# A change to a kernel

A Trainium2 kernel in Tile. Each change is traced through the code before it is run; then its result is given, and at the end why.

## The inputs

From the reference program:

~~~python
D_MODEL = 1024
BATCH = 1
SEQ = 512
DEPTH = 2
MLA_HEADS = 8
MLA_NOPE = 64
MLA_ROPE = 32
MLA_V = 64
Q_LORA = 384
KV_LORA = 256
ROPE_BASE = 10000.0
DSA_HEADS = 8
DSA_DIM = 64
IDX_HEADS = 8
IDX_DIM = 32
TOPK_MAX = 256
D_MIX = MLA_HEADS * MLA_V + DSA_HEADS * DSA_DIM
N_EXPERTS = 16
N_GROUPS = 4
EXPERTS_PER_GROUP = N_EXPERTS // N_GROUPS
TOP_K_EXPERTS = 2
GROUP_SCORE_K = 2
D_FF_EXPERT = 512
ALPHA = (2.0 * DEPTH) ** 0.25
BETA = (8.0 * DEPTH) ** -0.25
Q_BLOCK = 128
LN_EPS = 1e-5
RMS_EPS = 1e-6
SPLIT_SIZES = (Q_LORA, KV_LORA, MLA_ROPE, DSA_HEADS * DSA_DIM, DSA_DIM, DSA_DIM,
               IDX_HEADS * IDX_DIM, IDX_DIM, IDX_HEADS)
SPLIT_POINTS = tuple(int(v) for v in np.cumsum(SPLIT_SIZES)[:-1])
IN_COLS = int(sum(SPLIT_SIZES))
DSA_V_START = int(sum(SPLIT_SIZES[:5]))
kernel_name = 'hybrid_mla_dsa_grouped_moe_deepnorm'
_drawn_inputs = setup_inputs
def setup_inputs(seed: int = 0) -> dict:
    key = jax.random.key(seed)
    ks = jax.random.split(key, 20)
    f32 = jnp.float32
    nrm = lambda k, shape, s: jax.random.normal(k, shape, f32) * s
    col_scale = np.ones((IN_COLS,), np.float32)
    col_scale[DSA_V_START:DSA_V_START + DSA_DIM] = BETA
    w_in = nrm(ks[1], (DEPTH, D_MODEL, IN_COLS), D_MODEL ** -0.5) * jnp.asarray(col_scale)
    return {
        'x': jax.random.normal(ks[0], (BATCH, SEQ, D_MODEL), f32),
        'w_in': w_in,
        'q_norm_g': 1.0 + nrm(ks[2], (DEPTH, Q_LORA), 0.02),
        'w_q_up': nrm(ks[3], (DEPTH, Q_LORA, MLA_HEADS * (MLA_NOPE + MLA_ROPE)), Q_LORA ** -0.5),
        'kv_norm_g': 1.0 + nrm(ks[4], (DEPTH, KV_LORA), 0.02),
        'w_uk': nrm(ks[5], (DEPTH, KV_LORA, MLA_HEADS * MLA_NOPE), KV_LORA ** -0.5),
        'w_uv': nrm(ks[6], (DEPTH, KV_LORA, MLA_HEADS * MLA_V), BETA * KV_LORA ** -0.5),
        'w_o': nrm(ks[7], (DEPTH, D_MIX, D_MODEL), BETA * D_MIX ** -0.5),
        'ln1_g': 1.0 + nrm(ks[8], (DEPTH, D_MODEL), 0.02),
        'ln1_b': nrm(ks[9], (DEPTH, D_MODEL), 0.02),
        'router_w': nrm(ks[10], (D_MODEL, N_EXPERTS), D_MODEL ** -0.5),
        'router_bias': nrm(ks[11], (N_EXPERTS,), 0.01),
        'w_gate': nrm(ks[12], (DEPTH, N_EXPERTS, D_MODEL, D_FF_EXPERT), BETA * D_MODEL ** -0.5),
        'w_up': nrm(ks[13], (DEPTH, N_EXPERTS, D_MODEL, D_FF_EXPERT), BETA * D_MODEL ** -0.5),
        'w_down': nrm(ks[14], (DEPTH, N_EXPERTS, D_FF_EXPERT, D_MODEL), BETA * D_FF_EXPERT ** -0.5),
        'ln2_g': 1.0 + nrm(ks[15], (DEPTH, D_MODEL), 0.02),
        'ln2_b': nrm(ks[16], (DEPTH, D_MODEL), 0.02),
    }
def setup_inputs(seed=0):
    import zlib
    import numpy as np
    out = dict(_drawn_inputs(seed))
    spreads = {}
    factors = {'q_norm_g': 8.0, 'kv_norm_g': 8.0, 'router_bias': 3.895}
    for name, (base, spread) in spreads.items():
        noise = np.random.default_rng([zlib.crc32(name.encode()), seed]).standard_normal(out[name].shape)
        drawn = base * np.exp(spread * noise) if base else spread * noise
        out[name] = __import__('jax').numpy.asarray(drawn.astype(out[name].dtype))
    for name, factor in factors.items():
        out[name] = (out[name] * factor).astype(out[name].dtype)
    return out
~~~

## The kernel

This version passes the check below. Parts that the changes do not touch are left out, as marked.

~~~python
import numpy as np
from contextlib import ExitStack
import concourse.bass as bass
import concourse.tile as tile
from concourse import mybir
from concourse._compat import with_exitstack
F32 = mybir.dt.float32
BF = mybir.dt.bfloat16
F16 = mybir.dt.float16
F32R = mybir.dt.float32r
I32 = mybir.dt.int32
AF = mybir.ActivationFunctionType
OP = mybir.AluOpType
AX = mybir.AxisListType
L, T, D = 2, 512, 1024
NT = T // 128
NE, FF = 16, 512
ALPHA = (2.0 * L) ** 0.25
CAP = 128
BIG = 1e30
NU4, NX1, NU5, NBIG, NHL = 9, 4, 3, 12, 4
POOL_EVERY = 4
LOWER = 1500
NJ = 3
LATE = NE - NJ
QAT = 0
LAG = 2
AHEAD = 5
HEADS = "m0 m1d0 m2d1 m3d2 d3"
SC_MLA = 96.0 ** -0.5
SC_IDX = 32.0 ** -0.5
SC_IW = 8.0 ** -0.5
T_S, T_IQ, T_DKV, T_KVA, T_QA, T_DQ = 0, 1, 3, 4, 6, 9
N_COLT = 13
_C = {}
# ... lines 36 to 40 left out
NCONST = _off
NKEEP = _C["rkr"][0]
def make_rows():
    t = np.arange(128)[:, None] + 128 * np.arange(NT)[None, :] - 512
    rows = np.stack([t, 2 * t], axis=1)[..., None].repeat(NE, -1).reshape(128, 2 * NT * NE)
    return np.concatenate([rows, np.broadcast_to(np.arange(128)[None, :] + 1, (128, 128))], axis=1)
def make_consts():
    c = np.zeros((128, NCONST), np.float32)
    def put(name, a):
        o, w = _C[name]
        c[:, o:o + w] = a
# ... lines 52 to 59 left out
    put("gw", np.broadcast_to(np.tile(4.0 - np.arange(4), 4)[None], (128, 16)))
# ... lines 61 to 63 left out
def make_angles():
    half = 16
    inv = (np.float32(10000.0) ** (-np.arange(half, dtype=np.float32) / np.float32(half))).astype(np.float32)
    ang = (np.arange(T, dtype=np.float32)[None, :] * inv[:, None]).astype(np.float32)
    cos = np.cos(ang).astype(np.float32)
    sin = np.sin(ang).astype(np.float32)
    cos2 = np.concatenate([cos, cos])
    sin2 = np.concatenate([-sin, sin])
    base = np.arange(128)[:, None] - (np.arange(512)[None, :] - 384)
    parts = (np.concatenate([cos2, sin2, cos2, sin2]), np.where(base >= 0, 0.0, BIG).astype(mybir.dt.np(BF)),
             base.astype(np.float16))
    return np.concatenate([np.ascontiguousarray(a).view(np.float32) for a in parts], axis=1)
@with_exitstack
def block_kernel(ctx, tc, xT0, x0, win, wqk, wuv, wo, gvec, lnp, rw, rb, wgu, wdn, consts, angles, stripd, rowsd, out):
    nc = tc.nc
    PS = bass.MemoryType.PSUM
    cst = ctx.enter_context(tc.tile_pool(name="cst", bufs=1))
    big = ctx.enter_context(tc.tile_pool(name="big", bufs=NBIG))
    hlp = ctx.enter_context(tc.tile_pool(name="hlp", bufs=NHL))
    sl = ctx.enter_context(tc.tile_pool(name="sl", bufs=1))
    sm = ctx.enter_context(tc.tile_pool(name="sm", bufs=2))
    psp = ctx.enter_context(tc.tile_pool(name="psp", bufs=1, space=PS))
    drm = ctx.enter_context(tc.tile_pool(name="drm", bufs=1, space=bass.MemoryType.DRAM))
    cn = cst.tile([128, NKEEP], F32, name="cn")
    strip = cst.tile([128, 256], BF, name="strip")
    gv = cst.tile([128, L, 21], F32, name="gv")
    rwt = cst.tile([128, 8, NE], F32, name="rwt")
    rbt = cst.tile([128, NE], F32, name="rbt")
    rvs = cst.tile([128, 2 * NT * NE + 128], F16, name="rvs")
    rv = rvs[:, :2 * NT * NE].rearrange("p (c m) -> p c m", c=2)
    slot = rvs[:, 2 * NT * NE:]
    def C(name, a=0, b=None):
        o, w = _C[name]
        return cn[:, o + a:o + (w if b is None else b)]
    ident = C("id")
    def load_consts():
        nc.sync.dma_start(gv, gvec)
        nc.sync.dma_start(cn, consts[:, :NKEEP])
        nc.sync.dma_start(strip, stripd)
        nc.sync.dma_start(rwt, rw)
        nc.sync.dma_start(rvs, rowsd)
        nc.sync.dma_start(rbt, bass.AP(tensor=rb.tensor, offset=rb.offset, ap=[[0, 128], [1, NE]]))
        nc.vector.tensor_scalar(rbt, rbt, 0.5, None, op0=OP.add)
    def u4(name, dt=F32):
        return sl.tile([128, 1024], dt, name=name, tag="u4", bufs=NU4)
    def x4(name, dt=F32):
        return sl.tile([128, 1024], dt, name=name, tag="x4", bufs=NX1)
    def u4p(name, dt=F32):
        t = u4(name, dt)
        return t[:, :512], t[:, 512:]
    def x4p(name, dt=F32):
        t = x4(name, dt)
        return t[:, :512], t[:, 512:]
    def u5(name):
        return sl.tile([128, 1280], F32, name=name, tag="u5", bufs=NU5)
    def h2(name, dt=F32):
        return sl.tile([128, 512], dt, name=name, tag="h2", bufs=2)
    def ps(tag):
        return psp.tile([128, 512], F32, name=tag, bufs={"mm": 4, "tr": 2, "pv": 2}[tag])
    def bigt(dt=F32):
        return big.tile([128, 2048], dt, name="big")
    nlo = [0]
    def split(hi, lo, src, eng=None):
        i = nc.scalar.copy(hi, src).ins
        (eng or nc.vector).tensor_sub(lo, src, hi.bitcast(F32))
        return i
    def copy_rows(out, src):
        nc.sync.dma_start(out.bitcast(F32), src.bitcast(F32))
    def granule(raw, g, eng=None):
        if eng is None:
            nlo[0] += 1
            eng = nc.gpsimd if nlo[0] % POOL_EVERY == 0 else nc.vector
        t = hlp.tile([128, 2, 1024], F32R, name="hl")
        split(t[:, 0], t[:, 1], raw[:, g * 1024:(g + 1) * 1024], eng)
        return t[:, 0], t[:, 1]
    mhalf = cst.tile([128, 8], F32, name="mhalf")
    nc.vector.memset(mhalf, -0.5)
    def rsqrt(v, n, tag):
        y = sm.tile([128, n], F32, name=tag + "y")
        return y, nc.gpsimd.tensor_tensor(y, v, mhalf[:, :n], op=OP.pow).ins
    def transpose4(src, c0, tag="tr"):
        p = ps(tag)
        for k in range(4):
            last_T[0] = nc.tensor.transpose(p[:, k * 128:(k + 1) * 128], src[:, c0 + k * 128:c0 + (k + 1) * 128],
                                            ident).ins
        return p
    last_T = [None]
    def warm(n, tile, after):
        with tc.issue_after(after):
            for _ in range(2 * n):
                after = nc.tensor.matmul(tile[:, :256], strip[:, :128], strip, start=True, stop=True).ins
        return after
    last_load, last_mask = [None], [None]
    def ln_param(l, k, r):
        with tc.issue_after(last_load[0]):
            t, a = u4("lnp"), lnp[l, k]
            last_load[0] = nc.sync.dma_start(t, bass.AP(tensor=a.tensor, offset=a.offset, ap=[[0, 128], [1, D]])).ins
            r.append(t)
    xdr = [drm.tile([T, D], F32, name=f"xdr{l}") for l in range(L)]
    ydr = [drm.tile([2 * T, D], F32, name=f"ydr{l}") for l in range(L)]
    iqd = drm.tile([2, 2, 128, 384], F32, name="iqd")
    x1d = drm.tile([T, D], F32, name="x1d")
    def mm3(p, wh, wl, xh, xl, first, last):
        n = len(wh)
        for k in range(n):
            nc.tensor.matmul(p, wh[k], xh[k], start=(first and k == 0), stop=False)
            nc.tensor.matmul(p, wh[k], xl[k], start=False, stop=False)
        for k in range(n):
            nc.tensor.matmul(p, wl[k], xh[k], start=False, stop=(last and k == n - 1))
    def load_win(l, s, wraw):
        w = bigt()
        n = min(2, N_COLT - 2 * s) * 1024
        last_load[0] = nc.sync.dma_start(w[:, :n], win[l, :, 2 * s * 1024:2 * s * 1024 + n]).ins
        wraw[s] = w
    def attention(l, xh, xl, wraw, first, rest, x_dram):
        xh, xl = ([t.rearrange("p (k t) -> p k t", k=4) for t in x] for x in (xh, xl))
        def raw(s):
            for i in range(s + 1):
                if i not in wraw:
                    load_win(l, i, wraw)
            return wraw[s]
        done = {}
        def proj(ct):
            if l and ct == 0:
                raw((3 + AHEAD) // 2)
                for c in range(4):
                    done[c] = ps("mm" if c > 1 else "tr")
# ... lines 191 to 201 left out
            return done.pop(ct)
        def weights(ct, eng=None):
            w = granule(raw(ct // 2), ct % 2, eng or (nc.gpsimd if ct >= 3 else None))
            if ct + AHEAD < N_COLT:
                raw((ct + AHEAD) // 2)
            return w
        def project(p, w, ts, jj=(0, 1, 2), end=2):
            for j in jj:
                for k in range(8):
                    x = (xl if j == 2 else xh)[k // 4][:, k % 4, ts]
                    nc.tensor.matmul(p[:, ts], w[j == 1][:, k * 128:(k + 1) * 128], x, start=(j + k == 0),
                                     stop=(j == end and k == 7))
        ke, ko = x4p("ke")
        at = u4("at")
        acs, acm, adist = at[:, :512], at[:, 512:768].bitcast(BF), at[:, 768:].bitcast(F16)
        rkr = u4("rkr")[:, :NCONST - NKEEP]
        if l:
            with tc.issue_after(last_load[0]):
# ... lines 220 to 225 left out
        S, SR = u4p("S")
        nc.scalar.copy(S, p)
        nc.vector.tensor_mul(SR[64:128], p[64:128], acs[64:128])
        ik4, ikl = u4p("ik", F32R)
        split(ik4[0:32], ikl[0:32], p[0:32])
        for j, k in ((1, ikl), (2, ik4), (3, ikl)):
            copy_rows(ik4[32 * j:32 * (j + 1)], k[0:32])
        iq = [bigt(F32R)[:, :1536].rearrange("p (h t) -> p h t", h=4) for _ in range(2)]
        for i in range(2):
            p = proj(T_IQ + i)
            iqp = u4("iqp", F32R)
            split(iqp[:, :512], iqp[:, 512:], p)
            nc.sync.dma_start(iqd[i].rearrange("j p t -> p j t"),
                              iqp.bitcast(F32).rearrange("p (j t) -> p j t", j=2)[:, :, 128:])
# ... lines 240 to 242 left out
        p = proj(T_DKV)
        dkv, sq2 = u4p("dkv")
        nc.scalar.copy(dkv, p)
        kh, kl = u4p("kk", F32R)
        split(kh[0:64], kl[0:64], p[0:64])
        for k in (kh, kl):
            copy_rows(k[64:128], k[0:64])
# ... lines 250 to 253 left out
        dvt = sm.tile([128, NT, 128], F16, name="oh").rearrange("p a b -> p (a b)").bitcast(F32).rearrange("p (a b) -> p a b", a=NT)
        iwt = sm.tile([128, NT, 8], F32, name="iwt", bufs=1)
# ... lines 256 to 258 left out
        nc.scalar.activation(iwt, p.rearrange("p (a b) -> p a b", a=NT)[:, :, 32:40], AF.Copy, scale=SC_IW)
        DDt = u4("dd")
        DD3 = sm.tile([128, 128], F32, name="dd3", bufs=1)
        DD = [[C("d0")], [DDt[:, 0:256]], [DDt[:, 256:640]], [DDt[:, 640:1024], DD3]]
        kvg = u4p("kvg")
        sqk = u4p("sqk")
        def latents(i):
            p = proj(T_KVA + i)
            nc.scalar.activation(kvg[i], p, AF.Copy, scale=gv[:, l, 3 + i:4 + i])
            nc.scalar.activation(sqk[i], p, AF.Square)
        KVA_AT = ((1,0), (3,0))
        for i in range(1, NT):
            n = 128 * (i + 1)
            acc, work = u4p("aw")
            rel = None
            for h in range(8):
# ... lines 275 to 293 left out
            for _ in range(16):
                m8 = sm.tile([128, 8], F32, name="m8")
# ... lines 296 to 311 left out
        qg = [x4p("qg", F32R) for _ in range(3)]
        sqq = list(u4p("sqq")) + [sq2]
        for i in range(3):
            p = proj(T_QA + i)
# ... lines 316 to 318 left out
            nc.scalar.activation(sqq[i], p, AF.Square)
        wv = u4("wv")
        with tc.issue_after(anchor):
            nc.sync.dma_start(wv, wuv[l])
        wqs = []
        for i in range(2):
            w = bigt()
            last_load[0] = nc.sync.dma_start(w, wqk[l, i]).ins
            wqs.append(w)
        dqs = [bigt(F32R).rearrange("p (a b) -> p a b", a=4) for _ in range(2)]
        vs = bigt().rearrange("p (a b) -> p a b", a=4)
        for i in range(4):
            p = proj(T_DQ + i)
            qh, ql = u4p("dq", F32R)
            nc.scalar.activation(qh, p, AF.Copy, scale=-0.125)
            nc.vector.scalar_tensor_tensor(ql, p, -0.125, qh.bitcast(F32), op0=OP.mult, op1=OP.subtract)
# ... lines 335 to 339 left out
            if i == 0:
# ... lines 341 to 346 left out
                ms = sm.tile([128, 8], F32, name="ms")
# ... lines 348 to 350 left out
            if i == 2:
                bc = []
                dgt = u4("dg")
                for j, f in ((0, 1.0), (1, -SC_MLA)):
                    p = ps("pv")
                    for t in range(NT):
                        dg = dgt[:, j * 512 + t * 128:j * 512 + (t + 1) * 128]
                        nc.vector.tensor_scalar(dg, ident, rs[:, j * 4 + t:j * 4 + t + 1], f, op0=OP.mult, op1=OP.mult)
                        nc.tensor.matmul(p[:, t * 128:(t + 1) * 128], C("ones"), dg, start=True, stop=True)
                    bc.append(p)
        ckt = bigt(F32R)
        ckv = [(ckt[:, 1024 * i:1024 * i + 512], ckt[:, 1024 * i + 512:1024 * (i + 1)]) for i in range(2)]
        for i in range(2):
            nc.vector.tensor_mul(kvg[i], kvg[i], bc[0])
            split(*ckv[i], kvg[i], nc.gpsimd)
        cte, cto = u4p("ct")
        for c, a, b in ((cte, 0, 64), (cto, 64, 0)):
            nc.scalar.copy(c[a:a + 64], bc[1][a:a + 64])
            nc.vector.tensor_mul(c[b:b + 64], acs[b:b + 64], bc[1][b:b + 64])
        zz = u4("zz")
        with tc.issue_after(anchor):
            nc.gpsimd.memset(zz, 0.0)
        nc.sync.dma_start(ydr[l].rearrange("(p a) d -> p a d", a=8), zz[:, None, :].to_broadcast([128, 8, D]))
        wvh, wvl = granule(wv, 0, nc.gpsimd)
        for t in range(NT):
            p = ps("mm")
            xs = [[ckv[k][j][:, t * 128:(t + 1) * 128] for k in range(2)] for j in range(2)]
            ws = [[w[:, 512 * k:512 * (k + 1)] for k in range(2)] for w in (wvh, wvl)]
            mm3(p, *xs, *ws, True, True)
            nc.scalar.copy(vs[:, t, :], p)
        wuk = granule(wqs[0], 0, nc.gpsimd)
        wqu = []
        def wq(h, k):
            j = 3 * h + k
            if j // 8 == len(wqu):
                wqu.append(granule(wqs[(j // 8 + 1) // 2], (j // 8 + 1) % 2, nc.gpsimd))
            return [t[:, j % 8 * 128:(j % 8 + 1) * 128] for t in wqu[j // 8]]
        ch, cl = ([bigt(F32R).rearrange("p (k t) -> p k t", k=8) for _ in range(2)] for _ in range(2))
        pta, ptb = bigt(), bigt()
        PTS = [[(pta, 0), (pta, 512), (pta, 896), (pta, 1152)],
# ... lines 391 to 393 left out
        PO = [0, 128, 384, 768]
        def softmax_T(score, mask):
            pt = [t[:, o:o + 512 - 128 * kb] for kb, (t, o) in enumerate(PTS[npt[0] % 3])]
            npt[0] += 1
            mn = sm.tile([128, NT], F32, name="mn")
            su = sm.tile([128, NT], F32, name="su")
            P = u5("P")
# ... lines 401 to 408 left out
            rc = sm.tile([128, NT], F32, name="rc")
# ... lines 410 to 421 left out
        def pv(*heads):
            for kb in range(NT):
                for p, pt, val, s, _ in heads:
                    nc.tensor.matmul(p[s * 64:(s + 1) * 64, kb * 128:], val(kb), pt[kb],
                                     start=(kb == 0), stop=(kb == NT - 1), skip_group_check=True)
            for p, _, _, s, j in heads:
                seen.append(j)
                for i in range(2 if seen.count(j) == 2 else 0):
                    split(ch[i][:, j, :], cl[i][:, j, :], p[:, 256 * i:256 * (i + 1)])
        seen = []
        qs = {}
        def queries(hp):
            qs[hp] = u4p("q")
            for s in range(2):
                p = ps("mm")
                mm3(p, *zip(*(wq(2 * hp + s, k) for k in range(3))), *zip(*qg), True, True)
                nc.vector.tensor_mul(qs[hp][s], p, cto if s else cte)
        def latent(hp, order):
            p = ps("mm")
            ws = [[w[:, 512 * k + hp * 128:512 * k + (hp + 1) * 128] for k in range(2)] for w in wuk]
            mm3(p, *ws, *zip(*ckv), True, True)
            nc.scalar.copy(ke[0:64], p[0:64])
            nc.scalar.copy(ko[64:128], p[64:128])
# ... lines 445 to 449 left out
                def score(p, i, n):
                    nc.tensor.matmul(p[:, :n], q[:, i * 128:(i + 1) * 128], kk[:, :n], start=True, stop=True)
                pt = softmax_T(score, lambda i, n: acm[:, 384 - 128 * i:])
                yield po, pt, lambda kb, h=h: vs[:, kb, h * 64:(h + 1) * 64], s, hp
        def sparse(hp, order):
            po = ps("pv")
            for s in order:
                h = 2 * hp + s
                def score(p, i, n):
                    q = dqs[hp // 2][:, hp % 2 * 2 + s, i * 128:(i + 1) * 128]
                    n = max(n, 256)
                    nc.tensor.matmul(p[:, :n], q, kh[:, :n], start=True, stop=False)
                    nc.tensor.matmul(p[:, :n], q, kl[:, :n], start=False, stop=True)
                mt = {}
                def mask(i, n):
                    if i % 2 == 0:
                        mt[0] = u4("mh")
                    o = 0 if i % 2 == 0 else 128 * i
                    m = mt[0][:, o:o + n]
# ... lines 469 to 479 left out
        queries(0)
        for order in HEADS.split():
            heads = [(latent if c == "m" else sparse)(int(i), (0, 1) if k == 0 else (1, 0))
                     for k, (c, i) in enumerate(zip(order[::2], order[1::2]))]
            ready = []
            for s in range(2):
                for h in heads:
                    ready.append(next(h))
                    if len(ready) == 2:
                        pv(*ready)
                        ready = []
                if s == QAT and len(qs) < 4:
                    queries(len(qs))
        wos = []
        for i in range(4):
            w = bigt()
            last_load[0] = nc.sync.dma_start(w, wo[l, i]).ins
            wos.append(w)
        ln = []
        for k in range(2):
            ln_param(l, k, ln)
        g, b = ln
        wgb = u4("wgb")[:, :256].rearrange("p (a b c) -> p a b c", a=8, b=2)
        for j in range(2):
            nc.gpsimd.tensor_tensor(wgb[:, :, j, :], rwt,
                                    gv[:, l, 5 + 8 * j:13 + 8 * j][:, :, None].to_broadcast([128, 8, NE]), op=OP.mult)
        p = ps("pv")
        for k in range(8):
            nc.tensor.matmul(p[:, :2 * NE], C("ones"), wgb[:, k], start=(k == 0), stop=(k == 7))
        c01 = sm.tile([128, 2 * NE], F32, name="c01", bufs=1)
        nc.scalar.copy(c01, p[:, :2 * NE])
        R = route_tiles()
        lg = sm.tile([128, NT * NE], F32, name="lg", bufs=1)
        zs = [u4("z") for _ in range(NT)]
        for t in range(2):
            nc.sync.dma_start(zs[t], x_dram[t * 128:(t + 1) * 128, :])
        pre = {("gu", 0): load_gu(l, 0), ("gu", 1): [], ("gu", 2): [], "x1": []}
        gr, pp = {}, {}
        def mix(t, k, ii=(0, 1)):
            if k == 0:
                pp[t] = [ps("mm"), ps("mm")]
            if t % 2 == 0:
                gr[t // 2, k] = granule(wos[k // 2], k % 2)
            wh, wl = gr[t // 2, k]
            xa, xb = (x[t // 2][:, k, t % 2 * 128:(t % 2 + 1) * 128] for x in (ch, cl))
            for x, w, first, last in ((xa, wh, k == 0, False), (xa, wl, False, False), (xb, wh, False, k == 7)):
                for i in ii:
                    R["pe"] = nc.tensor.matmul(pp[t][i], x, w[:, i * 512:(i + 1) * 512], start=first, stop=last).ins
        xts, pls, sums = {}, {}, {}
        def half(t, i):
            if i == 0:
                xts[t], pls[t], sums[t] = u4p("xt"), ps("pv"), sm.tile([128, 2, 6], F32, name="lns")
            zi = zs[t][:, i * 512:(i + 1) * 512]
            nc.vector.scalar_tensor_tensor(zi, zi, ALPHA, pp[t][i], op0=OP.mult, op1=OP.add)
            nc.vector.bn_stats(sums[t][:, i], zi)
            end = t == NT - 1 and i == 1
            if end:
                warm(6, R["warm"], R["pe"])
            p = transpose4(zs[t], 512 * i)
            nc.scalar.copy(xts[t][i], p)
            if end:
                warm(4, R["warm"], last_T[0])
            for k in range(4 * i, 4 * i + 4):
# ... lines 543 to 546 left out
        def norm(t):
            z, lt = zs[t], lg[:, t * NE:(t + 1) * NE]
            x1 = x4("x1")
            pre["x1"].append(x1)
            mv = sm.tile([128, 2], F32, name="lnm")
            nc.vector.bn_aggr(mv, sums[t].rearrange("p a b -> p (a b)"))
            m = mv[:, 0:1]
            v = sm.tile([128, 1], F32, name="lnv")
            i = nc.vector.tensor_scalar(v, mv[:, 1:2], 1e-5, None, op0=OP.add).ins
            rs, R["rs", t] = rsqrt(v, 1, "ln")
            with tc.issue_after(i):
                nc.vector.scalar_tensor_tensor(x1, z, m, g, op0=OP.subtract, op1=OP.mult)
                nc.vector.scalar_tensor_tensor(lt, c01[:, :NE], m, pls[t][:, :NE], op0=OP.mult, op1=OP.subtract)
                i = nc.vector.scalar_tensor_tensor(lt, lt, rs, c01[:, NE:], op0=OP.mult, op1=OP.subtract).ins
            with tc.issue_after(R["rs", t] if t == NT - 1 else i):
                if t < NT - 1:
                    nc.vector.scalar_tensor_tensor(x1, x1, rs, b, op0=OP.mult, op1=OP.add)
                else:
                    nc.scalar.activation(x1, x1, AF.Copy, scale=rs)
                    R["x1"] = nc.gpsimd.tensor_add(x1, x1, b).ins
            (nc.sync if t == NT - 1 else nc.scalar).dma_start(xdr[l][t * 128:(t + 1) * 128, :], x1)
        for s in range(16):
            if s >= LAG:
                t, k = 2 * ((s - LAG) // 8) + 1, (s - LAG) % 8
                mix(t, k)
                if t == 1 and k == 7:
                    half(1, 0)
                    half(1, 1)
                    norm(1)
                    nc.sync.dma_start(zs[3], x_dram[3 * 128:, :])
                    pre["gu", 1] = load_gu(l, 1)
                    pre["xg"] = xg_tile(), xg_tile()
                    route(R, lg, 0, 2)
            t, k = 2 * (s // 8), s % 8
            mix(t, k)
            if k == 7:
                half(t, 0)
                half(t, 1)
                norm(t)
            if t == 0 and k == 7:
                nc.sync.dma_start(zs[2], x_dram[2 * 128:3 * 128, :])
        pre["wd", 0] = load_wd(l, 0)
        pre["gu", 2] = [load_gu(l, 2, j) for j in range(2)]
        R["warm"] = ps("mm")
        for i in range(2):
            for k in range(8 - LAG, 8):
                mix(3, k, (i,))
            half(3, i)
        norm(3)
        route(R, lg, 2, 4)
        return R, pre
    def xg_tile():
        t = u5("xg")[:, :D]
        with tc.issue_after(last_mask[0].ins):
            nc.gpsimd.memset(t, 0.0)
        return t
    def load_gu(l, e, part=None, after=None):
        ws = []
        for k in range(4) if part is None else (part,):
            w = bigt()
            i = nc.sync.dma_start(w, wgu[l, e, :, 2048 * k:2048 * (k + 1)]).ins
            if after is not None:
                tc.add_manual_dep(i, after.name, mybir.DependencyInfo(mybir.DependencyClass.Sync,
                                                                      mybir.DependencyReason.DATA),
                                  reason="small transfers first")
            ws.append(w)
        return ws if part is None else ws[0]
    def load_wd(l, e):
        ws = []
        for k in range(2):
            w = bigt()
            last_load[0] = nc.sync.dma_start(w, wdn[l, e, :, 2048 * k:2048 * (k + 1)]).ins
            ws.append(w)
        return ws
    def route_tiles():
        W = NT * NE
        R = {n: sm.tile([128, W], F32, name="r_" + n, bufs=1) for n in ("pos", "a2", "gm")}
        R["sel"] = sm.tile([128, W], BF, name="r_sel", bufs=1)
        R["gates"] = sm.tile([128, 2 * NT], F32, name="r_gates", bufs=1)
        R["cmi"] = sm.tile([128, 1], I32, name="r_cmi", bufs=1)
        R["rv"] = sm.tile([128, NT * NE], F16, name="r_rv", bufs=1)
        R["scr"] = u4("route")
        R["o"] = 0
        R["y"] = []
        return R
    def route(R, lg, ta, tb):
        n = tb - ta
        W = n * NE
        cs = slice(ta * NE, tb * NE)
        def st(m=W):
            t = R["scr"][:, R["o"]:R["o"] + m]
            R["o"] += m
            return t
        def tok(t):
            return t.rearrange("p (t e) -> p t e", t=n)
        def v4(t):
            return t.rearrange("p (g a b) -> p g a b", a=4, b=4)
        def v16(t):
            return t.rearrange("p (g a) -> p g a", a=16)
        G = 4 * n
# ... lines 647 to 690 left out
    def route_rest(R):
        W = NT * NE
        sel, gm, a2 = R["sel"], R["gm"], R["a2"]
        scr = u4("route2")
        t1, ws = scr[:, :4 * W], scr[:, 4 * W:4 * W + NT]
        def tok(t):
            return t.rearrange("p (t e) -> p t e", t=NT)
# ... lines 698 to 702 left out
        t16 = t1.rearrange("p (g a) -> p g a", a=16)
        nc.vector.tensor_mul(t16, t16, lt)
        nc.vector.reduce_sum(a2, t1.rearrange("p (a b) -> p a b", b=4), axis=AX.X)
        nc.vector.tensor_add(R["rv"], rv[:, 1], a2)
        cmx = scr[:, 4 * W + NT:4 * W + NT + 1]
        nc.vector.reduce_max(cmx, R["pos"], axis=AX.X)
        pm = ps("tr")
        warm(4, R["warm"], nc.tensor.transpose(pm[0:1, 0:128], cmx, ident).ins)
        cm1 = scr[:, 4 * W + NT + 1:4 * W + NT + 2]
        nc.vector.reduce_max(cm1[0:1], pm[0:1, 0:128], axis=AX.X)
        nc.vector.tensor_copy(R["cmi"][0:1], cm1[0:1])
        nc.vector.tensor_scalar(gm, gm, 0.5, 0.5, op0=OP.mult, op1=OP.add)
        nc.vector.tensor_mul(gm, gm, sel)
        nc.vector.reduce_sum(ws, tok(gm), axis=AX.X)
        nc.vector.reciprocal(ws, ws)
        nc.vector.scalar_tensor_tensor(tok(gm), tok(gm), 0.5 / ALPHA, ws[:, :, None].to_broadcast([128, NT, NE]),
                                       op0=OP.mult, op1=OP.mult)
        t2 = scr[:, 5 * W:6 * W]
        nc.vector.tensor_mul(t1[:, :W], gm, a2)
        nc.vector.reduce_sum(R["gates"][:, NT:], tok(t1[:, :W]), axis=AX.X)
        nc.vector.tensor_sub(t2, gm, t1[:, :W])
        nc.vector.reduce_sum(R["gates"][:, :NT], tok(t2), axis=AX.X)
    def silu_mul(h, pg, pu):
        nc.scalar.activation(h, pg, AF.Tanh, scale=0.5)
        nc.vector.scalar_tensor_tensor(h, h, 1.0, pg, op0=OP.add, op1=OP.mult)
        nc.vector.tensor_mul(h, h, pu)
    def ffn_plain(l, e, xg):
        def piece(w, k):
            t = u4("wp")
            nc.sync.dma_start(t, w[l, bass.ds(e, 1), :, k * 1024:(k + 1) * 1024].rearrange("o p m -> p (o m)"))
            return t
        xt = u4p("xt")
        for i in range(2):
            nc.scalar.copy(xt[i], transpose4(xg, 512 * i))
        pg, pu = ps("mm"), ps("mm")
        for k in range(8):
            lhs = xt[k // 4][:, (k % 4) * 128:(k % 4 + 1) * 128]
            w = piece(wgu, k)
            nc.tensor.matmul(pg, lhs, w[:, :FF], start=(k == 0), stop=(k == 7))
            nc.tensor.matmul(pu, lhs, w[:, FF:], start=(k == 0), stop=(k == 7))
        h, hT = u4p("h")
        silu_mul(h, pg, pu)
        nc.scalar.copy(hT, transpose4(h, 0))
        py = [ps("pv"), ps("pv")]
        for k in range(4):
            w = piece(wdn, k)
            for i in range(2):
                nc.tensor.matmul(py[i], hT[:, k * 128:(k + 1) * 128], w[:, i * 512:(i + 1) * 512],
                                 start=(k == 0), stop=(k == 3))
        for i in range(2):
            nc.scalar.copy(xg[:, i * 512:(i + 1) * 512], py[i])
    def experts(l, r, pre):
        scat = []
        st = {}
        def fetch(e):
            oh = sm.tile([128, NT, 128], F16, name="oh")
            pos = r["pos"].rearrange("p (t e) -> p t e", t=NT)[:, :, e:e + 1]
            nc.vector.tensor_tensor(oh, slot[:, None, :].to_broadcast([128, NT, 128]),
                                    pos.to_broadcast([128, NT, 128]), op=OP.is_equal)
            ii = sm.tile([128, 2], I32, name="ii", bufs=6)
            xg = pre["xg"][e % 2]
            st[e] = dict(xg=xg, ii=ii, oh=oh)
            index(e, 0)
            return nc.gpsimd.indirect_dma_start(out=xg, out_offset=None, in_=xdr[l],
                                                in_offset=bass.IndirectOffsetOnAxis(ap=ii[:, 0:1], axis=0),
                                                bounds_check=T - 1, oob_is_err=False).ins
        def index(e, j):
            p = ps("pv")
            for t in range(NT):
                m = (r["rv"] if j else rv[:, 0])[:, t * NE + e:t * NE + e + 1]
                st[e]["pe"] = nc.tensor.matmul(p[:, 0:1], st[e]["oh"][:, t, :], m, start=(t == 0),
                                               stop=(t == NT - 1)).ins
            st[e]["i"] = nc.vector.tensor_scalar(st[e]["ii"][:, j:j + 1], p[:, 0:1], (512.0, 1024.0)[j], None,
                                                 op0=OP.add).ins
        def rows_T(e, i):
            if i == 0:
                st[e]["x"] = u4("xh", F32R), u4("xl", F32R)
            xh, xl = st[e]["x"]
            p = transpose4(st[e]["xg"], 512 * i)
            st[e]["c"] = split(xh[:, i * 512:(i + 1) * 512], xl[:, i * 512:(i + 1) * 512], p)
        def gate_up(e, between):
            xh, xl = st[e]["x"]
            pg, pu = ps("mm"), ps("mm")
            for k in range(8):
                if k in between:
                    between[k]()
                with ExitStack() as stack:
                    if e == 0:
                        stack.enter_context(tc.issue_after((r["rs", 2], r["x1"])[k] if k < 2 else st[1]["i"]))
                    wh, wl = granule(pre["gu", e][k // 2], k % 2, nc.gpsimd if e == 0 and k < 2 else nc.vector if e == 0 else None)
                a, b = xh[:, k * 128:(k + 1) * 128], xl[:, k * 128:(k + 1) * 128]
                for x, w, last in ((a, wh, False), (b, wh, False), (a, wl, k == 7)):
# ... lines 795 to 799 left out
        def h_T(e):
            p = transpose4(st[e]["h"], 0)
            hh, hl = u4p("hT", F32R)
            r["anchor"] = split(hh, hl, p)
            st[e]["hT"] = (hh, hl)
        def down(e, between=None):
            hh, hl = st[e]["hT"]
            py = [ps("mm" if e == NE - 1 else "pv") for _ in range(2)]
            for k in range(4):
                if k == 2 and between is not None:
                    between()
                wh, wl = granule(pre["wd", e][k // 2], k % 2)
                a, b = hh[:, k * 128:(k + 1) * 128], hl[:, k * 128:(k + 1) * 128]
                for x, w, last in ((a, wh, False), (b, wh, False), (a, wl, k == 3)):
                    for i in range(2):
                        nc.tensor.matmul(py[i], x, w[:, i * 512:(i + 1) * 512],
                                         start=(k == 0 and x is a and w is wh), stop=last)
            if e >= LATE:
                y = bigt(F32R).rearrange("p (a b) -> p a b", a=2)
                gs = st[e]["gs"]
                def parts():
                    for i in range(2):
                        yh, yl = (y[:, j, i * 512:(i + 1) * 512] for j in range(2))
                        nc.scalar.activation(yh, py[i], AF.Copy, scale=gs)
                        nc.vector.scalar_tensor_tensor(yl, py[i], gs, yh.bitcast(F32), op0=OP.mult, op1=OP.subtract)
                r["y"].append(y)
                return parts() if e < NE - 1 else parts
            y = u4("y")
            for i in range(2):
                nc.scalar.copy(y[:, i * 512:(i + 1) * 512], py[i])
            scatter(e, y)
        def scatter(e, y):
            s = nc.gpsimd.indirect_dma_start(out=ydr[l], in_=y, in_offset=None,
                                             out_offset=bass.IndirectOffsetOnAxis(ap=st[e]["ii"][:, 1:2], axis=0),
                                             bounds_check=2 * T - 1, oob_is_err=False)
            for o in scat:
                tc.declare_no_dep(s.ins, o.ins, reason="rows of other tokens")
            scat.append(s)
        def late_rows(e):
            ohT, of = r["ohT"][e - LATE], h2("of")
            nc.gpsimd.tensor_copy(of, st[e]["oh"].rearrange("p a b -> p (a b)"))
            nc.scalar.copy(ohT, transpose4(of, 0))
            p = ps("pv")
            for t in range(NT):
                nc.tensor.matmul(p[:, 0:1], of[:, t * 128:(t + 1) * 128], r["gm"][:, t * NE + e:t * NE + e + 1],
                                 start=(t == 0), stop=(t == NT - 1))
            gs = sm.tile([128, 1], F32, name="gs")
            nc.vector.tensor_copy(gs, p[:, 0:1])
            st[e]["gs"] = gs
        g0 = fetch(0)
        fetch(1)
        warm(3, r["warm"], st[1]["pe"])
        with tc.issue_after(st[1]["i"]):
            route_rest(r)
        index(0, 1)
        index(1, 1)
        warm(8, r["warm"], st[1]["pe"])
        with tc.manual_schedule(engines={mybir.EngineType.SP}):
            overflow(l, r)
            pre["gu", 2] += [load_gu(l, 2, j) for j in (2, 3)]
        rows_T(0, 0)
        rows_T(0, 1)
        for e in range(NE):
            between = {}
            if e:
                between[2] = lambda: h_T(e - 1)
            if e + 1 < NE:
                between[5] = lambda: rows_T(e + 1, 0)
                between[6] = lambda: rows_T(e + 1, 1)
            if e == LATE - 1:
                r["ohT"] = [*u4p("ohT", F32R), u4p("ohT", F32R)[0]]
            if LATE - 1 <= e < NE - 1:
                between[3] = lambda: late_rows(e + 1)
            if e == 0:
                between[0] = lambda: (fetch(2), index(2, 1))
            if e + 3 < NE:
                between[7] = lambda: (fetch(e + 3), index(e + 3, 1))
            gate_up(e, between)
            if e:
                down(e - 1, (lambda: h_T(e)) if e == NE - 1 else None)
            if e + 1 < NE and ("wd", e + 1) not in pre:
                pre["wd", e + 1] = load_wd(l, e + 1)
            if e + 3 < NE:
                pre["gu", e + 3] = load_gu(l, e + 3)
        y_parts = down(NE - 1)
        r["ys"], pre["win"], ln = [], {}, []
        for t in range(NT):
            r["ys"].append(load_y(l, t))
            if t == (1 if l + 1 < L else 2):
                ln_param(l, 2, ln)
                ln_param(l, 3, ln)
            if l + 1 < L and t % 2:
                load_win(l + 1, t // 2, pre["win"])
        return y_parts, *ln
    def overflow(l, r):
        cnt = nc.values_load(r["cmi"][0:1, 0:1], min_val=0, max_val=T,
                             skip_runtime_bounds_check_because="a count of at most T tokens")
        od = drm.tile([NE, 128, NT], F32, name=f"od{l}")
        with tc.If(cnt > CAP):
            W = NT * NE
            scr = u4("oscr")
            ov, de = scr[:, :W], scr[:, W:2 * W]
            om = scr[:, 2 * W:3 * W].rearrange("p (e m) -> p e m", e=NE)
            nc.vector.tensor_scalar(ov, r["pos"], float(CAP) + 0.5, None, op0=OP.is_gt)
            d3 = de.rearrange("p (t e) -> p t e", t=NT)
            nc.vector.tensor_add(d3, r["a2"].rearrange("p (t e) -> p t e", t=NT),
                                 C("tok2")[:, :, None].to_broadcast([128, NT, NE]))
            nc.vector.tensor_scalar(de, de, -4096.0, None, op0=OP.add)
            nc.vector.tensor_mul(de, de, ov)
            nc.vector.tensor_scalar(de, de, 4096.0, None, op0=OP.add)
            nc.vector.tensor_copy(om, de.rearrange("p (t e) -> p e t", t=NT))
            nc.sync.dma_start(od.rearrange("e p m -> p e m"), om)
            with tc.For_i(0, NE, 1) as e:
                oe = sm.tile([128, NT], F32, name="o_oe", bufs=1)
                nc.sync.dma_start(oe, od[bass.ds(e, 1)].rearrange("o p m -> p (o m)"))
                oi = sm.tile([128, NT], I32, name="o_oi", bufs=1)
                nc.vector.tensor_copy(oi, oe)
                for t in range(NT):
                    xr = u4("xr")
                    nc.sync.dma_start(xr, xdr[l][t * 128:(t + 1) * 128, :])
                    ffn_plain(l, e, xr)
                    nc.gpsimd.indirect_dma_start(out=ydr[l],
                                                 out_offset=bass.IndirectOffsetOnAxis(ap=oi[:, t:t + 1], axis=0),
                                                 in_=xr, in_offset=None, bounds_check=2 * T - 1, oob_is_err=False)
    def load_y(l, t):
        y = bigt()
        with tc.issue_after(last_load[0]):
            last_load[0] = nc.sync.dma_start(y, ydr[l][2 * t * 128:2 * (t + 1) * 128, :].rearrange("(p a) d -> p (a d)", a=2)).ins
        return y
    def add_y(r, xs, t, a, two=False):
        y, ga = r["ys"][t][:, a * D:(a + 1) * D], r["gates"][:, a * NT + t:a * NT + t + 1]
        if two:
            nc.scalar.activation(y, y, AF.Copy, scale=ga)
            nc.gpsimd.tensor_add(xs[t], xs[t], y)
        else:
            nc.vector.scalar_tensor_tensor(xs[t], y, ga, xs[t], op0=OP.mult, op1=OP.add)
    def combine(l, r, y_parts, g, b, xs, win):
        last = l == L - 1
        xh, xl = ((None if last else [bigt(F32R), bigt(F32R)]) for _ in range(2))
        ys, pz, nm, va, rs, xt, ws = r["ys"], {}, {}, {}, {}, {}, {}
        def join(t, *ee):
            for e, i in ((e, i) for e in ee for i in range(2)):
                if e == 0:
                    pz[t, i] = ps("tr" if last and t == 2 else "pv" if t in (1, 2) else "mm")
                for j in range(2):
                    nc.tensor.matmul(pz[t, i], r["ohT"][e][:, t * 128:(t + 1) * 128],
                                     r["y"][e][:, j, i * 512:(i + 1) * 512], start=(e + j == 0),
                                     stop=(e == NJ - 1 and j == 1 and not (last and t == 3)))
        def mean(t):
            ss = sm.tile([128, 2], F32, name="cs")
            for i in range(2):
                zi = xs[t][:, i * 512:(i + 1) * 512]
                nc.vector.scalar_tensor_tensor(zi, pz[t, i], 1.0, zi, op0=OP.mult, op1=OP.add, accum_out=ss[:, i:i + 1])
            nm[t] = sm.tile([128, 1], F32, name="cnm")
            nc.vector.tensor_scalar(nm[t], ss[:, 0:1], ss[:, 1:2], -1.0 / D, op0=OP.add, op1=OP.mult)
            va[t] = sm.tile([128, 1], F32, name="cq")
            nc.scalar.activation(ys[t][:, :D], xs[t], AF.Square, bias=nm[t], accum_out=va[t])
        def var(t):
            v = sm.tile([128, 1], F32, name="cv")
            nc.vector.tensor_scalar(v, va[t], 1.0 / D, 1e-5 / ALPHA ** 2, op0=OP.mult, op1=OP.add)
            rs[t], _ = rsqrt(v, 1, "cl")
        def scale(t):
            nc.vector.scalar_tensor_tensor(xs[t], xs[t], nm[t], g, op0=OP.add, op1=OP.mult)
        def finish(t, i):
            c = slice(i * 512, (i + 1) * 512)
            z = xs[t][:, c]
            nc.vector.scalar_tensor_tensor(z, z, rs[t], b[:, c], op0=OP.mult, op1=OP.add)
            if last:
                store(t, c)
        def store(t, c=slice(0, D)):
            (nc.sync if last else nc.scalar).dma_start((out if last else x1d)[t * 128:(t + 1) * 128, c], xs[t][:, c])
        def parts(t, i):
            xt[t, i] = transpose4(xs[t], 512 * i, ("tr", "mm", "pv", "mm")[t]).rearrange("p (a b) -> p a b", a=4)
            nc.scalar.copy(cols(xh, t, i), xt[t, i])
        def cols(x, t, i):
            return x[i].rearrange("p (k t) -> p k t", k=4)[:, :, t * 128:(t + 1) * 128]
        def small(t, i):
            nc.vector.tensor_sub(cols(xl, t, i), xt[t, i], cols(xh, t, i).bitcast(F32))
        def copy_w(c):
            t = hlp.tile([128, 2, 1024], F32R, name="hl")
            src = win[c // 2][:, c % 2 * 1024:(c % 2 + 1) * 1024]
            nc.scalar.copy(t[:, 0], src)
            ws[c] = t[:, 0], t[:, 1], src
        def sub_w(c, eng=nc.vector):
            hi, lo, src = ws[c]
            eng.tensor_sub(lo, src, hi.bitcast(F32))
        def split_w(c, eng):
            copy_w(c)
            sub_w(c, eng)
        def gates_of(t):
            d = u4("dg")
            for a in range(2):
                ga = r["gates"][:, a * NT + t:a * NT + t + 1]
                nc.gpsimd.tensor_tensor(d[:, a * 128:(a + 1) * 128], ident, ga.to_broadcast([128, 128]), op=OP.mult)
            return d
        def join_y(t, d):
            for a in range(2):
                for i in range(2):
                    nc.tensor.matmul(pz[t, i], d[:, a * 128:(a + 1) * 128],
                                     ys[t][:, a * D + i * 512:a * D + (i + 1) * 512], start=False, stop=(a == 1))
        def normal(t):
            nr = sm.tile([128, 2], F32, name="cs")[:, 0:1]
            nc.vector.tensor_mul(nr, nm[t], rs[t])
            nc.scalar.activation(xs[t], xs[t], AF.Identity, bias=nr, scale=rs[t])
        def gain(t):
            nc.vector.tensor_mul(xs[t], xs[t], g)
            nc.gpsimd.tensor_add(xs[t], xs[t], b)
            store(t)
        E = mybir.EngineType
# ... lines 1009 to 1095 left out
        def rest():
            for u in range(2, 4):
                for i in range(2):
                    parts(u, i)
                for i in range(2):
                    small(u, i)
                store(u)
        return xh, xl, rest, [ws[c] for c in range(4)]
    xf, xh, xl, w0 = ([bigt(dt), bigt(dt)] for dt in (F32, F32R, F32R, F32))
    nc.vector.memset(strip, 0.0)
# ... lines 1106 to 1108 left out
    for a, b in [(0, 512), (512, 1024), (1024, 2048), (2048, 3072), (3072, 4096)]:
        d = a // 2048, (slice(None), slice(a % 2048, a % 2048 + b - a))
        nc.sync.dma_start(xf[d[0]][d[1]], xT0[:, a:b])
        if a >= w_at:
            c = w_at // 2048, (slice(None), slice(w_at % 2048, w_at % 2048 + 1024))
            nc.sync.dma_start(w0[c[0]][c[1]], win[0, :, w_at:w_at + 1024])
            w_at += 1024
        split(xh[d[0]][d[1]], xl[d[0]][d[1]], xf[d[0]][d[1]], nc.vector)
    load_consts()
    src = x0
    wraw = {0: w0[0], 1: w0[1]}
    rest = ws = None
    for l in range(L):
        r, pre = attention(l, xh, xl, wraw, ws, rest, src)
        y = experts(l, r, pre)
        wraw = pre["win"]
        new = combine(l, r, *y, pre["x1"], wraw)
        if l + 1 < L:
            xh, xl, rest, ws = new
        src = x1d
def layouts(a):
    c = np.ascontiguousarray
    x = a["x"].reshape(T, D)
    w = a["w_in"]
    qa, kva, kr, dq, dk, dv, iq, ik, iw = np.split(w, np.cumsum([384, 256, 32, 512, 64, 64, 256, 32]), axis=2)
    sw = np.concatenate([kr[:, :, 16:], kr[:, :, :16]], axis=2)
    pad = np.zeros((L, D, 24), w.dtype)
# ... lines 1136 to 1139 left out
    for h in range(8):
        nope, rope = q[:, :, h, :64], q[:, :, h, 64:]
        swap = np.concatenate([rope[..., 16:], rope[..., :16]], axis=2)
        heads.append(np.concatenate([rope, swap, nope] if h % 2 else [nope, rope, swap], axis=2))
    wqu = np.stack(heads, axis=2).reshape(L, 3, 128, 8, 128).transpose(0, 2, 3, 1, 4)
    wuk = a["w_uk"].reshape(L, 2, 128, 512).transpose(0, 2, 1, 3)
# ... lines 1146 to 1148 left out
    lnp = np.stack([a["ln1_g"], a["ln1_b"], a["ln2_g"], a["ln2_b"]], axis=1)
    gu = np.concatenate([a["w_gate"].reshape(L, NE, 8, 128, FF), a["w_up"].reshape(L, NE, 8, 128, FF)], axis=4)
    return {
        "xT0": c(x.T.reshape(8, 128, T).transpose(1, 0, 2)).reshape(128, 8 * T),
# ... lines 1153 to 1160 left out
        "rb": c(a["router_bias"].reshape(1, NE)),
        "wgu": c(gu.transpose(0, 1, 3, 2, 4)).reshape(L, NE, 128, 8 * 1024),
        "wdn": c(a["w_down"].reshape(L, NE, 4, 128, D).transpose(0, 1, 3, 2, 4)).reshape(L, NE, 128, 4096),
        "consts": make_consts(),
# ... lines 1165 to 1168 left out
def kernel(**inputs):
# ... lines 1170 to 1173 left out
    args = [nc.dram_tensor(n, v.shape, mybir.dt.from_np(v.dtype), kind="ExternalInput").ap()
            for n, v in arrays.items()]
    args.append(nc.dram_tensor("out_0_dram", (1, T, D), F32, kind="ExternalOutput").ap()
# ... lines 1177 to 1182 left out
~~~

## The check

Each version is built for the chip and then run in the instruction-level simulator with its race detector on. The run must end, and the outputs must be finite and agree with the reference within bounds. A version can fail by a data race, a semaphore race, a deadlock, NaN or inf, wrong values, a read of memory that it has not written, or a refusal by the build. The simulator fills memory that was never written with NaN and refuses most reads of bytes that still belong to an earlier tile. Tile gives a tile its slot at its first write; tiles of one tag take their slots in the order in which the code first writes them, while other ready work may be reordered; a deadlock over slots is found when the kernel is built.

## Change 1, to the kernel above

~~~diff
--- before.py
+++ after.py
@@ -134,7 +134,7 @@
             nlo[0] += 1
             eng = nc.gpsimd if nlo[0] % POOL_EVERY == 0 else nc.vector
         t = hlp.tile([128, 2, 1024], F32R, name="hl")
-        split(t[:, 0], t[:, 1], raw[:, g * 1024:(g + 1) * 1024], eng)
+        split(t[:, 0], t[:, 1], raw[g] if isinstance(raw, tuple) else raw[:, g * 1024:(g + 1) * 1024], eng)
         return t[:, 0], t[:, 1]
     mhalf = cst.tile([128, 8], F32, name="mhalf")
     nc.vector.memset(mhalf, -0.5)
@@ -513,7 +513,7 @@
         zs = [u4("z") for _ in range(NT)]
         for t in range(2):
             nc.sync.dma_start(zs[t], x_dram[t * 128:(t + 1) * 128, :])
-        pre = {("gu", 0): load_gu(l, 0), ("gu", 1): [], ("gu", 2): [], "x1": []}
+        pre = {("gu", 0): [load_gu(l, 0, j) for j in range(3)], ("gu", 1): [], ("gu", 2): [], "x1": []}
         gr, pp = {}, {}
         def mix(t, k, ii=(0, 1)):
             if k == 0:
@@ -586,7 +586,8 @@
             if t == 0 and k == 7:
                 nc.sync.dma_start(zs[2], x_dram[2 * 128:3 * 128, :])
         pre["wd", 0] = load_wd(l, 0)
-        pre["gu", 2] = [load_gu(l, 2, j) for j in range(2)]
+        pre["gu", 0] += [small_gu(l, 0, j) for j in range(3, 4)]
+        pre["gu", 2] = [load_gu(l, 2, j) for j in range(3)]
         R["warm"] = ps("mm")
         for i in range(2):
             for k in range(8 - LAG, 8):
@@ -611,6 +612,12 @@
                                   reason="small transfers first")
             ws.append(w)
         return ws if part is None else ws[0]
+    def small_gu(l, e, part):
+        ws = []
+        for k in range(2):
+            ws.append(u4("gu"))
+            nc.sync.dma_start(ws[k], wgu[l, e, :, 2048 * part + 1024 * k:2048 * part + 1024 * (k + 1)])
+        return tuple(ws)
     def load_wd(l, e):
         ws = []
         for k in range(2):
@@ -856,7 +863,7 @@
         warm(8, r["warm"], st[1]["pe"])
         with tc.manual_schedule(engines={mybir.EngineType.SP}):
             overflow(l, r)
-            pre["gu", 2] += [load_gu(l, 2, j) for j in (2, 3)]
+            pre["gu", 2] += [load_gu(l, 2, j) for j in range(3, 4)]
         rows_T(0, 0)
         rows_T(0, 1)
         for e in range(NE):
~~~

### Trace

1. The hunks, in order.
- `granule`: accepts a tuple and takes `raw[g]` as the source of `split`. The `hl` tile is unchanged.
- `pre["gu", 0]`: three `big` tiles (parts 0 to 2) instead of four.
- After the `mix` loop: part 3 of expert 0 comes from `small_gu`. `pre["gu", 2]` loads three `big` tiles instead of two.
- `small_gu`: two `u4("gu")` tiles, [128, 1024] F32, tag `u4`, `NU4` = 9 slots, loaded on `nc.sync`.
- After `overflow`: expert 2 loads part 3 only, instead of parts 2 and 3.

2. Indices. `gate_up` reads `pre["gu", e][k // 2], k % 2`. For e = 0, k = 0 to 5 hit `big` tiles 0 to 2. At k = 6 and 7, entry 3 is the tuple, read as `raw[0]` and `raw[1]`. `small_gu` loads columns 6144:7168 and 7168:8192, the columns the old part 3 (6144:8192) gave to granules 0 and 1. For e = 2 the list is parts 0, 1, 2 and then 3, in order. The values are unchanged.

3. Operands and writers. Both DMAs are F32 to F32 on the sync queue, with 128 partitions and 4 KiB rows. Each tile is written whole before `split` reads it, and Tile orders that read. `nc.scalar.copy(hi, src)` and `tensor_sub` receive a whole tile rather than a slice. `granule(wv, 0, ...)` slices, but `nc.sync.dma_start(wv, ...)` and `nc.gpsimd.tensor_add(x1, x1, b)` take whole tiles as operands, so the form is accepted. No pool grows, since tags and `bufs` stay the same.

4. Does `big` (12 slots) still close before the `If`? The `If` block in `overflow` is scheduled as one unit, so everything that it waits for must get a slot without help from work that waits for the block. Held across it before the change: gu0 4, gu1 4, wd0 2, gu2 2, total 12. After the change: gu0 3, gu1 4, wd0 2, gu2 3, total 12. The count equals `NBIG` in both versions.

5. Order of first writes in `big`. While `mix` runs, `ch`/`cl` hold 4 slots and `wos` 4. The old code gave gu0 the other 4, and now gu0 takes 3. The freeing side: `wos[i]` is freed after `granule` for t = 2, and `ch[0]`, `cl[0]` after `mix(1, 7)`. `ch[1]`, `cl[1]` are freed after `mix(3, 7)`. The sequence gu0, gu1, wd0, gu2 has 12 writes in both versions, so the n-th write takes the n-th freed slot. The last two wait for `ch[1]` and `cl[1]`, as before. After the `If`, gu2 part 3 is the 13th write. It waits for gu0 part 0, which `gate_up(0)` frees at k = 1. That is one fewer waiting load than before, so `big` gives no cycle.

6. The `u4` tag before the `If`. Tiles live at `small_gu`, in order of first write (beside `wgb`, read until `half(3, 1)`):
- `g` and `b`, read until `norm(3)`.
- `zs[2]` until `norm(2)`, and `zs[3]` until `norm(3)`.
- `R["scr"]`, written in `route(R, lg, 0, 2)` and used through `route(R, lg, 2, 4)`.
- `xts[2]`, short-lived.
- The two `gu` tiles.

Afterwards come `xts[3]` and `route2`. The peak at `half(3, 0)` is g, b, wgb, z3, scr, gu, gu, xt3, which makes 8. With z2 and xt2 not yet released it would be 10, one over the 9 slots, so xt3 waits for one of those two, and they release without any later `u4` write. This stretch fits.

7. Does the sync queue block on these loads? `small_gu` follows `load_wd(l, 0)` and precedes the gu2 loads. The last gu2 loads wait for `mix(3, 7)`. `half(3, 0)` first writes `xts[3]` on ScalarE, and by tag order that write must follow the two `gu` writes. The `gu` writes need only free `u4` slots, not `big` slots. In trace order they sit behind the wd0 loads, writes 8 and 9 of the sequence. Free slots come as 4 at the start, then ch0, cl0, wos0 to wos3 (10 in all), all released by work traced in the `s` loop. So writes 8 and 9 do not depend on `half(3, ·)`. gu2 parts 1 and 2 (writes 11, 12) wait for `ch[1]`/`cl[1]`. `mix(3, k, (1,))` for k = 6, 7 is traced after `half(3, 0)` on TensorE, and `half(3, 0)` needs `xts[3]`, which needs the `gu` writes, which come before writes 11 and 12. The chain runs forward only.

8. The `u4` tag inside the `If`. The two `gu` tiles are new holders across `overflow`, released only at k = 6, 7 of `gate_up(0)`. Other holders: `R["scr"]` and `route2`. The printed lines after the `If` read `pos`, `gm`, `rv` and `gates`, all `sm` tiles. Whether `route_rest` reads `scr` is in lines left out, but that function ends before the `If`. So 7 slots remain. Inside, `oscr` is read until `nc.vector.tensor_copy(om, ...)` and the DMA to `od`, before the `For_i`. In the loop body, per t: `xr` (live throughout), `xt` (through the 8 gate pieces), `wp` (one at a time), and `h`. The minimum need is xr, xt, one wp and oscr if still held, 4 in all. Then xr, h, wp and oscr, again 4. Seven slots are enough, and each `wp` is released by its two matmuls.

9. The `u4` tag in `gate_up(0)`. `rows_T(0, 0)` takes `xh`, `xl` (2), read through k = 7. With the `gu` pair that makes 4. At k = 5, `rows_T(1, 0)` takes 2 more, making 6. The tile `st[e]["h"]` is allocated in lines 795 to 799, which are left out. If it is a `u4` tile, it comes after k = 7, when the `gu` pair and `x(0)` are released. The peak of 6 is below 9. From e = 1 on, the holdings are those of the old version.

10. `tc.issue_after` at k = 6, 7 for e = 0 wraps the same two instructions of `split`, on ScalarE and `nc.vector`, and its anchor `st[1]["i"]` is unchanged. `manual_schedule` on SP now covers one load instead of two. That load waits for gu0 part 0, whose readers at k = 0, 1 need no later SP work. For l = 1 the counts repeat, because `wraw` and `xh`/`xl` are released before `mix`. No semaphore or PSUM use is changed by hand.

11. Weighing. Data and indices match, and every new tile is written whole before it is read. `big` holds exactly 12 across the `If`, and `u4` has room in each stretch counted. The riskiest new item is the pair `ws.append(u4("gu"))` held across `with tc.If(cnt > CAP)`. It is closed by `bufs=NU4` with 9 slots against a need of at most 2 + 4. A slot deadlock found at build remains the residual risk, through lifetimes in lines left out. The version should pass.

Verdict before the run: it passes the check (chance of passing: 82 in 100).

### Result

The version deadlocked.

~~~text
DeadlockException: Deadlock detected!
Tile hl_3120 (needed by I-3121, InstTensorCopy from kernel.py::127) is waiting for a slot of tag 'hl' (without tag= or offset=, a tile's tag is its name) of pool 'hlp' (bufs=4); all of that tag's slots are held by hl_3084, hl_3093, hl_3102, hl_3111.
Tile oh_3295 (needed by I-3296, InstTensorTensor from kernel.py::767) is waiting for a slot of tag 'oh' (without tag= or offset=, a tile's tag is its name) of pool 'sm' (bufs=2); all of that tag's slots are held by oh_3066, oh_3163.
Tile oscr_2693 (needed by I-2692, BassTileConditionalBlock from kernel.py::905) is waiting for a slot of tag 'u4' of pool 'sl' (bufs=9); only 2 of that tag's slots are held (by gu_2452, gu_2454), but this control-flow block can't start until as many are free as its body uses.
If the tiles on a line above must be live at the same time, raise bufs= for their tag or give some of them another tag.
  line 1185, in kernel: with tile.TileContext(nc) as tc:
~~~

## Trying a fix

The `u4` line says `oscr_2693` belongs to the block at the `If`, and that only `gu_2452` and `gu_2454` hold two of nine slots. Seven free slots are too few: the block reserves slots for its body's use. Python unrolls `for t in range(NT)` into four times `xr`, `xt`, twelve `wp` and `h`, 60 tiles plus `oscr`, likely capped at nine. `ws.append(u4("gu"))` set this off; its tiles are released at k = 6, 7 of `gate_up(0)`, behind the block. The `hl` and `oh` lines are work stalled behind it. Part 3 needs 2048 columns in tags the block never uses. `x4` is full of `x1`; `u5` has one slot beside two `xg`, and `h2` has two. Loading after the block would lose the early load.

~~~diff
--- before.py
+++ after.py
@@ -135,5 +135,8 @@
             eng = nc.gpsimd if nlo[0] % POOL_EVERY == 0 else nc.vector
         t = hlp.tile([128, 2, 1024], F32R, name="hl")
-        split(t[:, 0], t[:, 1], raw[g] if isinstance(raw, tuple) else raw[:, g * 1024:(g + 1) * 1024], eng)
+        pieces = raw[g] if isinstance(raw, tuple) else [raw[:, g * 1024:(g + 1) * 1024]]
+        n = 1024 // len(pieces)
+        for j, src in enumerate(pieces):
+            split(t[:, 0, j * n:(j + 1) * n], t[:, 1, j * n:(j + 1) * n], src, eng)
         return t[:, 0], t[:, 1]
     mhalf = cst.tile([128, 8], F32, name="mhalf")
@@ -614,9 +617,9 @@
         return ws if part is None else ws[0]
     def small_gu(l, e, part):
-        ws = []
-        for k in range(2):
-            ws.append(u4("gu"))
-            nc.sync.dma_start(ws[k], wgu[l, e, :, 2048 * part + 1024 * k:2048 * part + 1024 * (k + 1)])
-        return tuple(ws)
+        a, b, c = u5("gu")[:, :1024], h2("gu"), h2("gu")
+        o = 2048 * part
+        for t, s, n in ((a, 0, 1024), (b, 1024, 512), (c, 1536, 512)):
+            nc.sync.dma_start(t, wgu[l, e, :, o + s:o + s + n])
+        return [a], [b, c]
     def load_wd(l, e):
         ws = []
~~~

No `u4` tile is then newly held across the `If`, while `big` still holds 12. The body of `overflow` and `ffn_plain` use neither `u5` nor `h2`. No pool grows, and the columns 1024, 512 and 512 cover part 3 once. The risk is a left-out line that needs the third `u5` or an `h2` slot before k = 7 of `gate_up(0)`. An `h` tile taken from `h2` after k = 7 would find its slot released, so the risk looks modest. Chance of passing: 84 in 100.

The patched version passed the check.

The run confirms that the build finds an order once the pair leaves `u4`, and that the outputs stay right; no chip ran it. It does not prove the cap at nine, nor which left-out lines use `u5` or `h2`. The patch cures the fault for the check and keeps the early load. It gives up the spare `u5` slot and both `h2` slots until k = 6, 7 of `gate_up(0)`, and part 3 takes three DMAs.

## Why change 1 failed

The deciding rule comes from the message: a control-flow block cannot start "until as many are free as its body uses". The message does not print how a body's use is counted. Seven free slots were refused although the trace finds only 4 tiles that must be live at one time, so the use is likely counted over the body's allocations, up to `bufs`. In the passing kernel no `u4` tile from before the block is held across it, so its 61 allocations on nine slots do no harm there.

On a chip. The build stops while the instructions are being ordered, so no program exists and nothing reaches a chip.

The trace in hindsight. Step 8 went wrong: "The minimum need is xr, xt, one wp and oscr if still held, 4 in all. ... Seven slots are enough". It assumed, without checking, that the body takes slots one at a time as straight-line code does. Step 4 had already said the block "is scheduled as one unit", but applied that only to `big`. Step 11 repeats the error with "a need of at most 2 + 4", and it puts the residual risk in lines left out, although the deciding lines are printed. The `big` count of 12 in steps 4 and 5 stands, and the patched version keeps it.

To carry over. When a change makes a tile live across a `tc.If` block and releases it only after the block, check whether the body allocates from the same tag. Where the body does not use the held tiles themselves, the block starts only when as many slots are free as its body uses, so compare the body's allocations, likely capped at `bufs`, with `bufs` minus the held tiles, and not its peak of live tiles. A tag that the body never uses can hold a tile across it.
